# A change to a kernel

A Trainium2 kernel in raw Bass. Each change is traced through the code before it is run; then its result is given, and at the end why.

## The inputs

From the reference program:

~~~python
D_MODEL = 1024
BATCH = 1
SEQ = 256
DEPTH = 2
GRID_W = 64
CTX_LEN = 256
NORM_EPS = 1e-6
MLA_HEADS = 8
MLA_Q_RANK = 256
MLA_KV_RANK = 128
MLA_NOPE = 64
MLA_ROPE = 32
MLA_V = 64
MLA_WIDTH = MLA_HEADS * MLA_V
ROPE_BASE = 10000.0
Q_BLOCK = 128
POOL_WINDOWS = (2, 4, 8, 16)
POOL_WIDTH = 512
POOL_GROUP = POOL_WIDTH // len(POOL_WINDOWS)
GLA_HEADS = 4
GLA_DK = 64
GLA_DV = 128
GLA_KW = GLA_HEADS * GLA_DK
GLA_WIDTH = GLA_HEADS * GLA_DV
GLA_GATE_RANK = 16
GLA_TAU = 16.0
GLA_CHUNK = 64
N_BRANCH = 3
IN_NAMES = ('mla_q', 'mla_kv', 'mla_kr', 'mla_gate', 'pool_x', 'pool_gate',
            'gla_q', 'gla_k', 'gla_v', 'gla_af', 'gla_ab', 'gla_gate', 'merge')
IN_SIZES = (MLA_Q_RANK, MLA_KV_RANK, MLA_ROPE, MLA_WIDTH, POOL_WIDTH, POOL_WIDTH,
            GLA_KW, GLA_KW, GLA_WIDTH, GLA_GATE_RANK, GLA_GATE_RANK, GLA_WIDTH, N_BRANCH * D_MODEL)
D_IN = sum(IN_SIZES)
DEPTH_2 = 1
RWKV_WIDTH = D_MODEL // 2
RWKV_HEAD = 64
DECAY_RANK = 64
AAA_RANK = 64
def setup_inputs(seed=0):
    out = dict(first_inputs(seed))
    for name, value in second_inputs(seed + 1).items():
        if name != "x":
            out[name + "_2"] = value
    return out
def setup_inputs(seed=0):
    import zlib
    import numpy as np
    out = dict(_drawn_inputs(seed))
    spreads = {}
    factors = {'mla_q_norm': 8.0,
     'mla_kv_norm': 4.345,
     'gla_af_b': 3.654,
     'gla_ab_b': 3.695,
     'b_gate_2': 8.0,
     'rwkv_w2_2': 8.0,
     'rwkv_lnx_b_2': 4.798,
     's5_a_re_2': 200.0,
     's5_b_glu_2': 8.0,
     'ffn_conv_b_2': 3.582,
     's5_a_im_2': 36.768,
     's5_b_re_2': 50.632,
     's5_b_im_2': 51.384,
     's5_c_re_2': 50.936,
     's5_c_im_2': 50.888,
     's5_log_step_2': 39.232}
    for name, (base, spread) in spreads.items():
        noise = np.random.default_rng([zlib.crc32(name.encode()), seed]).standard_normal(out[name].shape)
        drawn = base * np.exp(spread * noise) if base else spread * noise
        out[name] = jnp.asarray(drawn.astype(out[name].dtype))
    for name, factor in factors.items():
        out[name] = (out[name] * factor).astype(out[name].dtype)
    return out
~~~

## The kernel

This version passes the check below. Parts that the changes do not touch are left out, as marked.

~~~python
from collections import namedtuple
from contextlib import ExitStack
import numpy as np
import concourse.bass as bass
from concourse import mybir
P = 128
D = 1024
KD = D // P
SEQ = 256
CTX = 256
TOK = SEQ + CTX
DEPTH = 2
HEADS, NOPE, ROPE, VDIM = 8, 64, 32, 64
QK = NOPE + ROPE
GRID_W = 64
ROPE_BASE = 10000.0
WINDOWS = (2, 4, 8, 16)
PAD = max(WINDOWS) // 2
# ... lines 19 to 25 left out
FF = 2816
FT = FF // P
# ... lines 28 to 33 left out
PANEL = 16
SLOTS = 5
# ... lines 36 to 41 left out
Stage = namedtuple("Stage", "tensor scalar vector gpsimd", defaults=(None, None, None, None))
Tile = namedtuple("Tile", "products scalar vector", defaults=(None, None))
def part(array, l, r0, nr, c0, nc, row=0, col=0):
    return Piece(array, (l, slice(r0, r0 + nr), slice(c0, c0 + nc)), False, row, col)
def tiles_of(array, l, rows, c0, cols):
    return [[part(array, l, k * P, P, c0 + m * P, P)] for m in range(cols // P) for k in range(rows // P)]
# ... lines 48 to 50 left out
def stream_plan():
    plan, order = {}, []
# ... lines 53 to 60 stand in the diff
              + rotated("w_in", l, k * P, IN_AT["mla_kr"], QK) for k in range(KD)]
        add(f"mla_in{l}", z("mla_q") + z("mla_kv") + kr + z("mla_gate"))
# ... lines 63 to 70 left out
        add(f"gla_in{l}", z("gla_q") + z("gla_k") + a + z("gla_gate"))
        add(f"gla_v{l}", [[part("w_in", l, k * P, P, IN_AT["gla_v"] + n * P, P)] for k in range(KD) for n in range(4)])
# ... lines 73 to 78 stand in the diff
                merge += tiles_of("w_in", l, D, IN_AT["merge"] + b * D + m * P, P) + tiles_of(name, l, 512, m * P, P)
        add(f"merge{l}", merge)
# ... lines 81 to 93 left out
    add("out2", tiles_of("w_out_2", 0, D, 0, D))
# ... lines 95 to 98 left out
    add("ff_down", tiles_of("ffn_w_down_2", 0, FF, 0, D))
    return plan, order
def vector_plan():
    at, src, n = {}, [], 0
    def add(name, array, l, cols):
        nonlocal n
        at[name] = (n, cols)
        src.append((n, cols, array, l))
        n += cols
# ... lines 108 to 123 left out
        at[name] = (n, cols)
        n += cols
    return at, src, n
def constant_plan():
# ... lines 128 to 137 left out
    half = ROPE // 2
    inv = np.float32(ROPE_BASE) ** (-np.arange(0, half, 2, dtype=np.float32) / np.float32(half))
# ... lines 140 to 143 left out
    rope = np.zeros((P, TOK), np.float32)
    rope[NOPE:QK, :SEQ], rope[NOPE:QK, SEQ:] = np.cos(ang).T, 1.0
# ... lines 146 to 152 stand in the diff
def build(nc, weights, vectors, constants, x_in, c_in, out):
    plan, order = stream_plan()
    vec_at, _, n_vec = vector_plan()
# ... lines 156 to 162 left out
    with ctx:
        def sb(name, cols):
            return ctx.enter_context(nc.sbuf_tensor(name, [P, cols], F32))
        def sem(name):
            return ctx.enter_context(nc.semaphore(name))
# ... lines 168 to 178 stand in the diff
            if kind not in shared_sems:
                shared_sems[kind] = [sem(kind), 0]
            shared_sems[kind][1] += n
            return shared_sems[kind][0], shared_sems[kind][1] - n
        def vec(name):
            return vec_sb[:, vec_at[name][0]:sum(vec_at[name])]
        def const(name):
            return const_sb[:, const_at[name][0]:sum(const_at[name])]
        def region(base, at, *dims):
            n = int(np.prod(dims))
            assert at + n <= base.shape[1], (at, n, base.shape)
            v = base[:, at:at + n]
            if len(dims) == 1:
                return v
            names = "abcd"[:len(dims)]
            return v.rearrange(f"p ({' '.join(names)}) -> p {' '.join(names)}",
                               **dict(zip(names[1:], dims[1:])))
# ... lines 196 to 201 left out
        def wide(a, n):
            k = len(a.shape)
            v = a.rearrange("p (a o) -> p a o", o=1) if k == 2 else a.rearrange("p a (b o) -> p a b o", o=1)
            return v.to_broadcast(list(a.shape) + [n])
        def each(a, n):
            return a.rearrange("p (o a) -> p o a", o=1).to_broadcast([a.shape[0], n, a.shape[1]])
# ... lines 208 to 214 left out
        steps = {}
# ... lines 216 to 218 left out
            def lhs(self, pe, i, cols=(0, P), n=1):
                p = i // PANEL
                assert p >= self.panel
                while self.panel < p:
                    self.panel += 1
                    pe.wait_ge(panel_loaded[self.panel % SLOTS], 16 * (self.panel // SLOTS + 1))
                at = ((p % SLOTS) * PANEL + i % PANEL) * P
                return panels[:, at + cols[0]:at + (n - 1) * P + cols[1]]
            def product(self, pe, o, lhsT, rhs, start=True, stop=True, signal=None):
                mm = pe.matmul(o, lhsT, rhs, start=start, stop=stop)
                if signal is not None:
                    mm.then_inc(signal, 1)
                elif self.freed < self.panel:
                    self.freed += 1
                    mm.then_inc(panel_used, 1)
        blocks = Blocks()
        stages = []
        def projection(name, tiles, bank0=0, banks=8, gpsimd=None):
# ... lines 237 to 241 left out
            def tensor(pe):
                for i, t in enumerate(tiles):
                    if i >= banks:
                        if n_act[i - banks]:
                            pe.wait_ge(by_act, a0 + n_act[i - banks])
                        if n_dve[i - banks]:
                            pe.wait_ge(by_dve, d0 + n_dve[i - banks])
# ... lines 249 to 254 left out
            def scalar(act):
                for i, t in enumerate(tiles):
                    if t.scalar is not None:
                        act.wait_ge(filled, f0 + i + 1)
                        t.scalar(act, ps[:, bank0 + i % banks, :]).then_inc(by_act, 1)
            def vector(dve):
                for i, t in enumerate(tiles):
                    if t.vector is not None:
                        dve.wait_ge(filled, f0 + i + 1)
                        t.vector(dve, ps[:, bank0 + i % banks, :]).then_inc(by_dve, 1)
            stages.append(Stage(tensor, scalar, vector, gpsimd))
        def chain(block0, rhs, n, rows=P, cols=(0, P)):
            return [((block0 + k, cols), r, rows, 0, n, k == 0, k == len(rhs) - 1) for k, r in enumerate(rhs)]
        def copied(dst, n, func=ACT.Copy, rows=P, **kw):
# ... lines 269 to 300 stand in the diff
        gains = [region(small, 168 + 16 * l, KD, 2) for l in range(DEPTH)]
        posts = [region(small, 200 + 16 * l, KD, 2) for l in range(DEPTH)]
        alpha = region(small, 232, 2, NCH)
# ... lines 304 to 366 stand in the diff
            by_dve, d0 = shared("serial_dve_took", len(tiles))
            def tensor(pe):
                for i, t in enumerate(tiles):
                    if i >= banks:
                        pe.wait_ge(by_dve, d0 + i - banks + 1)
                    for j, (lhsT, rhs, rows, c0, n, start, stop) in enumerate(t.products):
                        blocks.product(pe, ps[0:rows, i % banks, c0:c0 + n], blocks.lhs(pe, *lhsT), rhs, start, stop,
                                       filled if j == len(t.products) - 1 else None)
            def scalar(act):
                for i, t in enumerate(tiles):
                    act.wait_ge(filled, f0 + i + 1)
                    t.scalar(act, ps[:, i % banks, :]).then_inc(by_act, 1)
            def vector(dve):
                for i, t in enumerate(tiles):
                    dve.wait_ge(by_act, a0 + i + 1)
                    t.vector(dve, ps[:, i % banks, :]).then_inc(by_dve, 1)
            stages.append(Stage(tensor, scalar, vector, None))
        def level_update(name, tiles, per, gpsimd):
            filled, f0 = shared("level_filled", len(tiles))
            def tensor(pe):
                for i, t in enumerate(tiles):
                    for j, (lhsT, rhs, rows, c0, n, start, stop) in enumerate(t.products):
                        blocks.product(pe, ps[0:rows, i, c0:c0 + n], lhsT, rhs, start, stop,
                                       filled if j == len(t.products) - 1 else None)
            def vector(dve):
                for i, t in enumerate(tiles):
                    dve.wait_ge(filled, f0 + (i // per + 1) * per)
                    t.vector(dve, ps[:, i, :])
            stages.append(Stage(tensor, None, vector, gpsimd))
        def merge(name, block0, branches, h, merged, T, sig, tmp, bias=None):
# ... lines 397 to 414 left out
            def scalar(act):
                for i in range(KD * nb):
                    act.wait_ge(filled, f0 + 2 * i + 1)
                    if i >= 4:
                        act.wait_ge(mixed, m0 + i - 3)
                    col = i // nb + (i % nb) * KD
                    kw = {} if bias is None else dict(bias=bias[:, col:col + 1])
                    act.activation(sig[:, i % 4, :], ps[:, 2 * (i % 4), 0:T], ACT.Sigmoid, **kw).then_inc(gated, 1)
            def vector(dve):
                step = steps["dve"]
                for i in range(KD * nb):
# ... lines 426 to 430 left out
                    if b:
                        dve.wait_ge(mixed, m0 + i + 1)
                        step(dve.tensor_tensor(merged[:, m, :], merged[:, m, :], tmp, ALU.add))
# ... lines 434 to 450 stand in the diff
            k_rope, rope_tmp = room(TOK), room(2, TOK)
            q_h, k_h = room(HEADS, TQ), room(HEADS, TOK)
            v_t = room(4, 512)
            lat_sq, root, inverse = room(3 * TOK), room(2 * TOK), room(2 * TOK)
            b0 = plan[f"mla_in{l}"]
            rope = const("rope")
            def rotate(dst, T, tmp):
                def vector(dve, b):
                    dve.tensor_tensor(dst, b[NOPE:QK, 0:T], rope[NOPE:QK, 0:T], ALU.mult)
# ... lines 460 to 495 stand in the diff
            projection(f"mla_up{l}", tiles)
            room.at -= 3 * TOK + 4 * TOK
# ... lines 498 to 501 left out
            share = region(small, 308, 2, 2)
            items = [(hd, q0, 0 if q0 == 0 else SEQ) for hd in range(HEADS) for q0 in range(0, TQ, SEQ)]
            n_items = len(items)
            scored, topped, expd = sem(f"scored{l}"), sem(f"topped{l}"), sem(f"expd{l}")
            normed, turned = sem(f"normed{l}"), sem(f"turned{l}")
            turned_act, turned_dve = sem(f"turned_act{l}"), sem(f"turned_dve{l}")
            valued, gated = sem(f"valued{l}"), sem(f"y_gated{l}")
            scale = float(QK) ** -0.5
# ... lines 510 to 595 left out
            W = SEQ + 2 * PAD
# ... lines 597 to 606 left out
            b0 = plan[f"pool_in{l}"]
# ... lines 608 to 613 left out
            def windows(pool):
                step = steps["pool"]
                for g, w in enumerate(WINDOWS):
                    src, size, lo = padded[:, g, :, :], 1, 0
                    first = True
                    for n in range(g + 1):
                        dst = (sum_a, sum_b)[n % 2]
                        back, ahead = (1, 0) if first else (size // 2, size // 2)
                        lo, hi = lo + back, W - (lo + back)
# ... lines 623 to 630 stand in the diff
            tiles = []
# ... lines 632 to 640 left out
            v_filled = sem(f"gla_v_filled{l}")
            def v_tensor(pe):
                b0 = plan[f"gla_v{l}"]
# ... lines 644 to 665 left out
            for i in range(4):
                bias = vec(("af_b", "ab_b")[i // 2] + str(l))[:, i % 2:i % 2 + 1]
# ... lines 668 to 672 left out
            soft_done = sem(f"soft_done{l}")
            def decay_scalar(act):
                steps["act"](act.activation(soft, soft, ACT.Exp, scale=-1.0))
                act.activation(soft, soft, ACT.Ln, bias=1.0).then_inc(soft_done, 1)
            def decay_vector(dve):
                dve.wait_ge(soft_done, 1)
                steps["dve"](dve.tensor_tensor(log_a, log_a, soft, ALU.subtract))
# ... lines 680 to 685 stand in the diff
            q_pad, state = low(2, 2, TQ), low(2, 2, P)
# ... lines 687 to 693 stand in the diff
            def gla_after(dve):
                step = steps["dve"]
                flat = lambda a: a.rearrange("p h t -> p (h t)")
# ... lines 697 to 709 stand in the diff
            two = lambda a: a.rearrange("p (a c) o -> p a (c o)", a=2)
# ... lines 711 to 715 left out
            e_ready, e_done = sem(f"gla_e_ready{tag}"), sem(f"gla_e_done{tag}")
            def exp_vector(dve):
# ... lines 718 to 732 left out
                ins.then_inc(e_ready, 1)
# ... lines 734 to 738 left out
            def exp_scalar(act):
# ... lines 740 to 742 left out
                act.activation(e_pos, e_pos, ACT.Exp, scale=-1.0 / GLA_TAU).then_inc(e_done, 1)
            def exp_gpsimd(pool):
                if d:
                    pool.memset(attn, 0.0)
                else:
                    steps["pool"](pool.memset(attn, 0.0))
# ... lines 749 to 754 stand in the diff
                for tt in range(4):
                    for pair in range(2):
                        c0 = (tt % 2) * 256 + pair * P
                        mm = pe.transpose(ps[:, tt // 2, c0:c0 + P], k_dec[:, pair, tt * P:(tt + 1) * P], const("ident"))
                    if tt % 2:
                        mm.then_inc(k_turned, 1)
# ... lines 761 to 769 left out
            def intra_vector(dve):
                mask = each(const("upto" if d == 0 else "since").bitcast(U32), nt)
                for hd in range(4):
                    dve.wait_ge(s_filled, hd + 1)
                    dve.copy_predicated(attn[:, hd, :, :], mask, ps[:, 2 + hd, 0:TQ].rearrange("p (t n) -> p t n", n=P))
            stages.append(Stage(intra_tensor, intra_scalar, intra_vector, None))
            kv_filled, kv_taken = sem(f"gla_kv_filled{tag}"), sem(f"gla_kv_taken{tag}")
            carried = sem(f"gla_carried{tag}")
# ... lines 778 to 787 left out
            def state_vector(dve):
                n = 0
                for i, c in enumerate(visits[:-1]):
                    for pair in range(2):
# ... lines 792 to 805 left out
                        ins.then_inc(kv_taken, 1)
                        n += 1
            def state_scalar(act):
                n = 0
                for i, c in enumerate(visits[:-1]):
                    for pair in range(2):
                        act.wait_ge(kv_taken, n + 1)
                        act.activation(states[:, pair, visits[i + 1], :], state[:, i % 2, pair, :], ACT.Copy,
                                       scale=alpha[:, pair, c:c + 1]).then_inc(carried, 1)
# ... lines 815 to 817 left out
            for hd in range(4):
# ... lines 819 to 826 left out
                if d == 0:
                    tiles.append(Tile(products, copied(o_sum[:, hd, :], TQ)))
                else:
# ... lines 830 to 835 stand in the diff
        NC = T // CH
        PC = 4 * NC
        xS = xT[:, :, 0:T]
# ... lines 839 to 850 stand in the diff
        g_t, bonus, y_rw = room(4, T), room(4, T), room(4, T)
        r_pad, a_pad, k_pad, b_pad = [room(PC, 2, CH) for _ in range(4)]
# ... lines 853 to 861 left out
        tiles = []
# ... lines 863 to 867 left out
        shifted = sem("shifted")
# ... lines 869 to 883 left out
        room = Room(work, temp_at)
        lw, a_t, kk, k2, b_t, e_t, ex_t, tmp, root, inv = [room(4, T) for _ in range(10)]
        e1, e2, e3 = [room(4, T) for _ in range(3)]
        tiles = []
# ... lines 888 to 958 left out
        room = Room(work, temp_at)
# ... lines 960 to 963 left out
        def block_tiles(lhs, rhs, vector=None, scalar=None):
# ... lines 965 to 977 left out
        tiles = block_tiles(lambda i: pads(b_pad, i), lambda i: pads(a_pad, i), masked(ab, "before"))
        tiles += block_tiles(lambda i: pads(a_pad, i), lambda i: pads(b_pad, i), masked(inv_m, "level1_turned"))
        tiles += block_tiles(lambda i: pads(k_pad, i), lambda i: pads(a_pad, i), masked(ak, "before"))
# ... lines 981 to 986 left out
            dve.tensor_tensor(inv_t, inv_t, each(const("ident"), PC), ALU.add)
        def level_scalar(b):
            def gpsimd(pool):
                pool.tensor_tensor(level, ab, each(const(f"level{b}"), PC), ALU.mult)
# ... lines 991 to 1003 left out
        room = Room(work, temp_at)
        ab_, k_tok, inv_t_, b_tok, v_low, ak_ = [room(PC, P) for _ in range(6)]
# ... lines 1006 to 1035 left out
        tiles = []
# ... lines 1037 to 1131 left out
        tiles = [Tile([(y_bd[:, 8 * g + i, :], const("ident2"), P, i * CH, CH, True, True) for i in range(8)], None, y_out(g))
                 for g in range(2)]
# ... lines 1134 to 1217 left out
        tiles = []
# ... lines 1219 to 1229 left out
        def into_frame(eng, who):
            step, i = steps[who], own[who]
            tt = lambda o, a, b, op: eng.tensor_tensor(o[:, i, :], a[:, i, :], b[:, i, :], op)
# ... lines 1233 to 1238 left out
        def out_of_frame(eng, who):
            step, i = steps[who], own[who]
            tt = lambda o, a, b, op: eng.tensor_tensor(o[:, i, :], a[:, i, :], b[:, i, :], op)
# ... lines 1242 to 1282 left out
        tiles = []
# ... lines 1284 to 1292 left out
        projection("s5_glu", [Tile(chain(plan["s5_glu"] + 4 * m, [y_s5[:, k, :] for k in range(4)], T),
                                   copied(y_sig[:, m, :], T, ACT.Sigmoid, bias=vec("b_glu")[:, m:m + 1])) for m in range(4)])
        stages.append(Stage(None, None, lambda dve: dve.tensor_tensor(y_s5, y_s5, y_sig, ALU.mult), None))
# ... lines 1296 to 1304 stand in the diff
        gelu = room(2, T)
        up_filled, affine, convolved = sem("up_filled"), sem("affine"), sem("convolved")
        gelud, hidden_done = sem("gelud"), sem("hidden_done")
# ... lines 1308 to 1315 left out
        def up_scalar(act):
            for j in range(FT):
                for v in range(2):
# ... lines 1319 to 1322 left out
                    act.activation(conv[:, j % 2, v, :], ps[:, i % 8, 0:T], ACT.Identity, bias=vec("conv_b")[:, m:m + 1],
                                   scale=tap(2, m)).then_inc(affine, 1)
                act.wait_ge(convolved, 2 * j + 1)
                act.activation(gelu[:, j % 2, :], conv[:, j % 2, 0, :], ACT.Gelu_apprx_tanh).then_inc(gelud, 1)
        def up_vector(dve):
            step = steps["dve"]
            for j in range(FT):
                for v in range(2):
                    i, m = 2 * j + v, j + v * FT
                    dve.wait_ge(affine, i + 1)
# ... lines 1333 to 1335 left out
                                             ALU.add).then_inc(convolved, 1)
                dve.wait_ge(gelud, j + 1)
# ... lines 1338 to 1345 stand in the diff
        block = ctx.enter_context(nc.Block())
        @block.sync
# ... lines 1348 to 1353 stand in the diff
                n = PANEL * P
# ... lines 1355 to 1362 stand in the diff
        @block.tensor
        def _(pe):
# ... lines 1365 to 1369 left out
        def _(act):
# ... lines 1371 to 1376 left out
        def _(dve):
# ... lines 1378 to 1392 left out
    _, order = stream_plan()
# ... lines 1394 to 1402 left out
    for at, cols, array, l in sources:
        v[:, at:at + cols] = by_partition(inputs[array][l], cols)
    at, cols = vec_at["log_step"]
    v[:, at:at + cols] = by_partition(np.repeat(inputs["s5_log_step_2"][0], 64), cols)
    for name, array in (("c_re", "s5_c_re_2"), ("c_im", "s5_c_im_2")):
        at, cols = vec_at[name]
# ... lines 1409 to 1417 left out
    constants = np.ascontiguousarray(np.concatenate(list(constant_plan().values()), 1)).astype(np.float32)
# ... lines 1419 to 1430 left out
~~~

## The check

Each version is built for the chip and then run in the instruction-level simulator with its race detector on. The run must end, and the outputs must be finite and agree with the reference within bounds. A version can fail by a data race, a semaphore race, a deadlock, NaN or inf, wrong values, a read of memory that it has not written, or a refusal by the build. The simulator fills memory that was never written with NaN and refuses most reads of bytes that still belong to an earlier tile.

## Change 1, to the kernel above

~~~diff
--- before.py
+++ after.py
@@ -53,8 +53,9 @@
     def add(name, blocks):
         plan[name] = len(order)
         order.extend(blocks)
-    for l in range(DEPTH):
-        add(f"mod{l}", tiles_of("mod_w", l, D, 0, 3 * D))
+    def mod(l):
+        add(f"mod{l}", [[part("mod_w", l, k * P, P, n * 512 + q * P, P)] for n in range(6) for k in range(KD) for q in range(4)])
+    mod(0)
     for l in range(DEPTH):
         z = lambda name: tiles_of("w_in", l, D, IN_AT[name], IN_SIZES[name])
         kr = [[part("w_in", l, k * P, P, IN_AT["mla_kr"], ROPE, 0, NOPE)]
@@ -73,6 +74,8 @@
         add(f"pool_w{l}", [[Piece("pool_w", (l, g), False, 0, 0)] for g in range(len(WINDOWS))])
         add(f"gla_w{l}", [[part("gla_af_w2", l, 0, 16, m * P, P)] for m in range(2)]
             + [[part("gla_ab_w2", l, 0, 16, m * P, P, 16)] for m in range(2)])
+        if l + 1 < DEPTH:
+            mod(l + 1)
         merge = []
         for m in range(KD):
             for b, name in enumerate(("w_branch_mla", "w_branch_pool", "w_branch_gla")):
@@ -146,7 +149,8 @@
     rope[QK:, :SEQ] = (np.sin(ang) * sign).T
     t["rope"] = rope
     share = [1.0 / (np.clip(pos + w // 2, 0, SEQ) - np.clip(pos - w // 2, 0, SEQ)) for w in WINDOWS]
-    t["share"] = np.broadcast_to(f(np.concatenate(share))[None], (P, 4 * SEQ))
+    edges = [np.concatenate([a[:PAD], a[-PAD:]]) for a in share]
+    t["share"] = np.broadcast_to(f(np.concatenate(edges))[None], (P, 4 * 2 * PAD))
     t["carry"] = np.broadcast_to(f(np.arange(TOK) % CH != 0)[None], (P, TOK))
     t["step"] = np.broadcast_to(f(np.arange(SEQ))[None], (P, SEQ))
     return t
@@ -168,11 +172,11 @@
         panels = sb("panels", SLOTS * PANEL * P)
         vec_sb, const_sb = sb("vec_sb", n_vec), sb("const_sb", n_const)
         x_sb, h_sb, work = sb("x_sb", KD * TOK), sb("h_sb", KD * TOK), sb("work", WORK)
-        small = sb("small", 600)
+        small = sb("small", 1024)
         ps = ctx.enter_context(nc.psum_tensor("ps", [P, 8, 512], F32))
         panel_loaded = [sem(f"panel_loaded{i}") for i in range(SLOTS)]
         panel_used = sem("panel_used")
-        inputs_loaded, stage_done, out_stored = sem("inputs_loaded"), sem("stage_done"), sem("out_stored")
+        inputs_loaded, x_loaded, stage_done, out_stored = sem("inputs_loaded"), sem("x_loaded"), sem("stage_done"), sem("out_stored")
         dve_step, act_step, pool_step = sem("dve_step"), sem("act_step"), sem("pool_step")
         shared_sems = {}
         def shared(kind, n):
@@ -269,32 +273,28 @@
             return lambda act, b: act.activation(dst, b[0:rows, 0:n], func, **kw)
         def copied_dve(dst, n):
             return lambda dve, b: dve.tensor_copy(dst, b[:, 0:n])
-        def sums(name, squares, n, width, eps, root, inverse, lhsT="ones", after=None):
+        def sums(groups, root, inverse, after=None):
             (summed, s0), (rooted, r0) = shared("squares_summed", 1), shared("rooted", 1)
-            per = 512 // n
-            used = -(-len(squares) // per)
+            at = np.cumsum([0] + [n for _, n, _ in groups]).tolist()
             def tensor(pe):
-                for i, group in enumerate(squares):
-                    for k, s in enumerate(group):
-                        last = i == len(squares) - 1 and k == len(group) - 1
-                        blocks.product(pe, ps[:, i // per, (i % per) * n:(i % per + 1) * n], const(lhsT), s,
-                                       k == 0, k == len(group) - 1, summed if last else None)
+                for i, (squares, n, _) in enumerate(groups):
+                    for k, s in enumerate(squares):
+                        last = i == len(groups) - 1 and k == len(squares) - 1
+                        blocks.product(pe, ps[:, i, 0:n], const("ones"), s, k == 0, k == len(squares) - 1,
+                                       summed if last else None)
             def scalar(act):
                 act.wait_ge(summed, s0 + 1)
-                for b in range(used):
-                    m = min(512, len(squares) * n - b * 512)
-                    ins = act.activation(root[:, b * 512:b * 512 + m], ps[:, b, 0:m], ACT.Sqrt,
-                                         bias=eps_col[:, eps:eps + 1], scale=1.0 / width)
+                for i, (_, n, width) in enumerate(groups):
+                    ins = act.activation(root[:, at[i]:at[i + 1]], ps[:, i, 0:n], ACT.Sqrt, bias=eps_col[:, 0:1],
+                                         scale=1.0 / width)
                 ins.then_inc(rooted, 1)
             def vector(dve):
                 dve.wait_ge(rooted, r0 + 1)
-                m = len(squares) * n
-                steps["dve"](dve.reciprocal(inverse[:, 0:m], root[:, 0:m]))
+                steps["dve"](dve.reciprocal(inverse[:, 0:at[-1]], root[:, 0:at[-1]]))
                 if after is not None:
                     after(dve)
             stages.append(Stage(tensor, scalar, vector))
         eps_col = region(small, 0, 4)
-        EPS_NORM, EPS_LNX, EPS_NONE = 0, 1, 2
         c_sb = region(small, 4, KD, 2)
         silu_c = region(small, 20, KD, 2)
         mods = [region(small, 40 + 64 * l, 24, 2) for l in range(DEPTH)]
@@ -304,63 +304,151 @@
         alpha_arg = region(small, 250, 2, NCH)
         tail = region(small, 270, 2, NCH)
         def start_scalar(act):
-            act.wait_ge(inputs_loaded, 64)
+            act.wait_ge(inputs_loaded, 48)
             act.activation(silu_c, c_sb, ACT.Silu)
         def start_vector(dve):
             dve.memset(eps_col[:, 0:1], EPS)
             dve.memset(eps_col[:, 1:2], LNX_EPS)
             dve.memset(eps_col[:, 2:3], 0.0)
-            dve.wait_ge(inputs_loaded, 64)
+            dve.wait_ge(inputs_loaded, 48)
+            dve.wait_ge(x_loaded, 16)
         stages.append(Stage(None, start_scalar, start_vector, None))
-        mod_filled = sem("mod_filled")
-        def mod_tensor(pe):
-            for l in range(DEPTH):
-                for m in range(24):
+        mod_filled, mod_row, mod_used, mod_turned = sem("mod_filled"), sem("mod_row"), sem("mod_used"), sem("mod_turned")
+        row_sb = region(small, 512, 512)
+        MOD_CHUNKS = 6
+        def modulation(l, chunks):
+            def tensor(pe):
+                for n in chunks:
+                    i = l * MOD_CHUNKS + n
+                    if i:
+                        pe.wait_ge(mod_row, i)
                     for k in range(KD):
-                        w = blocks.lhs(pe, plan[f"mod{l}"] + m * KD + k)
-                        blocks.product(pe, ps[:, l, 2 * m:2 * m + 2], w, silu_c[:, k, :], k == 0, k == KD - 1,
-                                       mod_filled if m == 23 and k == KD - 1 else None)
-        def mod_vector(dve):
-            step = steps["dve"]
-            for l in range(DEPTH):
-                dve.wait_ge(mod_filled, l + 1)
-                step(dve.tensor_tensor(mods[l], ps[:, l, 0:48].rearrange("p (m c) -> p m c", c=2),
-                                       wide(vec(f"mod_b{l}"), 2), ALU.add))
-                dve.scalar_tensor_tensor(gains[l], mods[l][:, 8:16, :], 1.0, wide(vec(f"pre{l}"), 2), ALU.add, ALU.mult)
-                step(dve.tensor_tensor(posts[l], mods[l][:, 16:24, :], wide(vec(f"post{l}"), 2), ALU.mult))
-        stages.append(Stage(mod_tensor, None, mod_vector, None))
+                        w = blocks.lhs(pe, plan[f"mod{l}"] + (n * KD + k) * 4, (0, P), 4)
+                        blocks.product(pe, ps[0:2, 6, :], silu_c[:, k, :], w, k == 0, k == KD - 1,
+                                       mod_filled if k == KD - 1 else None)
+                    pe.wait_ge(mod_row, i + 1)
+                    if i:
+                        pe.wait_ge(mod_used, i)
+                    for q in range(4):
+                        mm = pe.transpose(ps[:, 7, 2 * q:2 * q + 2], row_sb[0:2, q * P:(q + 1) * P], const("ident")[0:2, 0:2])
+                    mm.then_inc(mod_turned, 1)
+            def scalar(act):
+                for n in chunks:
+                    i = l * MOD_CHUNKS + n
+                    act.wait_ge(mod_filled, i + 1)
+                    if i:
+                        act.wait_ge(mod_turned, i)
+                    act.activation(row_sb[0:2, :], ps[0:2, 6, :], ACT.Copy).then_inc(mod_row, 1)
+            def vector(dve):
+                step = steps["dve"]
+                for n in chunks:
+                    i = l * MOD_CHUNKS + n
+                    m = slice(4 * n, 4 * n + 4)
+                    dve.wait_ge(mod_turned, i + 1)
+                    ins = dve.tensor_tensor(mods[l][:, m, :], ps[:, 7, 0:8].rearrange("p (m c) -> p m c", c=2),
+                                            wide(vec(f"mod_b{l}")[:, m], 2), ALU.add)
+                    ins.then_inc(mod_used, 1)
+                    dve.wait_ge(mod_used, i + 1)
+                    m8 = slice(4 * n % 8, 4 * n % 8 + 4)
+                    if n // 2 == 1:
+                        step(dve.scalar_tensor_tensor(gains[l][:, m8, :], mods[l][:, m, :], 1.0,
+                                                      wide(vec(f"pre{l}")[:, m8], 2), ALU.add, ALU.mult))
+                    elif n // 2 == 2:
+                        step(dve.tensor_tensor(posts[l][:, m8, :], mods[l][:, m, :], wide(vec(f"post{l}")[:, m8], 2), ALU.mult))
+            return Stage(tensor, scalar, vector, None)
+        def fuse(*others):
+            parts = (stages.pop(),) + others
+            def both(name):
+                fs = [f for f in (p[name] for p in parts) if f is not None]
+                return (lambda eng: [f(eng) for f in fs]) if fs else None
+            stages.append(Stage(*(both(i) for i in range(4))))
         def squares_stage(dst, src):
             def scalar(act):
                 act.activation(dst, src, ACT.Square)
             stages.append(Stage(None, scalar, None, None))
-        def prenorm(name, T, x, h, affine):
-            sq = region(work, 0, KD, T)
-            root, inverse = region(work, KD * T, T), region(work, KD * T + 512, T)
-            squares_stage(sq, x)
-            def after(dve):
+        def scaled_by(gain):
+            def vector(dve, m, x, h, inverse):
+                return dve.scalar_tensor_tensor(h[:, m, :], x[:, m, :], gain[:, m:m + 1], inverse, ALU.mult, ALU.mult)
+            return vector, None
+        def modulated_by(l, spans):
+            def vector(dve, m, x, h, inverse):
+                for t0, n, c in spans:
+                    ins = dve.scalar_tensor_tensor(h[:, m, t0:t0 + n], x[:, m, t0:t0 + n], gains[l][:, m, c:c + 1],
+                                                   inverse[:, t0:t0 + n], ALU.mult, ALU.mult)
+                return ins
+            def scalar(act, m, h):
+                for t0, n, c in spans:
+                    act.activation(h[:, m, t0:t0 + n], h[:, m, t0:t0 + n], ACT.Identity, bias=mods[l][:, m, c:c + 1])
+            return vector, scalar
+        def norm(T, x, h, scale, at, add=None, ready=None):
+            sq, root, inverse = region(work, at, KD, T), region(work, at + KD * T, T), region(work, at + KD * T + T, T)
+            order = [5, 6, 7, 0, 1, 2, 3, 4]
+            (times, t0), (by_pool, p0), (by_dve, d0) = shared("o_times", KD), shared("x_pool_added", 3), shared("x_dve_added", 5)
+            (squared, q0), (summed, s0), (rooted, r0) = shared("x_squared", KD), shared("x_summed", 1), shared("x_rooted", 1)
+            scaled, c0 = shared("x_scaled", KD)
+            def tensor(pe):
+                for i, m in enumerate(order):
+                    pe.wait_ge(squared, q0 + i + 1)
+                    blocks.product(pe, ps[:, 0, 0:T], const("ones"), sq[:, m, :], i == 0, i == KD - 1,
+                                   summed if i == KD - 1 else None)
+            def scalar(act):
+                dve_first = [0, 1, 2, 3, 4, 5, 6, 7]
+                for i, m in enumerate(order):
+                    if add is not None:
+                        if i < 3:
+                            act.wait_ge(by_pool, p0 + i + 1)
+                        else:
+                            act.wait_ge(by_dve, d0 + i - 2)
+                    act.activation(sq[:, m, :], x[:, m, :], ACT.Square).then_inc(squared, 1)
+                act.wait_ge(summed, s0 + 1)
+                act.activation(root, ps[:, 0, 0:T], ACT.Sqrt, bias=eps_col[:, 0:1], scale=1.0 / D).then_inc(rooted, 1)
+                if scale[1] is not None:
+                    for m in range(KD):
+                        act.wait_ge(scaled, c0 + m + 1)
+                        scale[1](act, m, h)
+            def vector(dve):
                 step = steps["dve"]
-                step(dve.tensor_tensor(h, x, each(inverse, KD), ALU.mult))
-                affine(dve)
-            sums(name, [[sq[:, k, :] for k in range(KD)]], T, D, EPS_NORM, root, inverse, after=after)
-        def residual(name, block0, rhs, T, x, gain_cols, at):
+                if add is not None:
+                    o, inv = add
+                    for i, m in enumerate(order):
+                        dve.tensor_tensor(o[:, m, :], o[:, m, :], inv, ALU.mult).then_inc(times, 1)
+                        if i >= 4:
+                            j = order[i - 1]
+                            dve.wait_ge(times, t0 + i)
+                            dve.tensor_tensor(x[:, j, :], x[:, j, :], o[:, j, :], ALU.add).then_inc(by_dve, 1)
+                    dve.wait_ge(times, t0 + KD)
+                    dve.tensor_tensor(x[:, 4, :], x[:, 4, :], o[:, 4, :], ALU.add).then_inc(by_dve, 1)
+                dve.wait_ge(rooted, r0 + 1)
+                step(dve.reciprocal(inverse, root))
+                if ready is not None:
+                    ready(dve)
+                for m in range(KD):
+                    scale[0](dve, m, x, h, inverse).then_inc(scaled, 1)
+            def gpsimd(pool):
+                for i, m in enumerate(order[:3]):
+                    pool.wait_ge(times, t0 + i + 1)
+                    pool.tensor_tensor(x[:, m, :], x[:, m, :], add[0][:, m, :], ALU.add).then_inc(by_pool, 1)
+                    pool.wait_ge(by_pool, p0 + i + 1)
+            return Stage(tensor, scalar, vector, gpsimd if add is not None else None)
+        def residual(name, block0, rhs, T, gain_cols, at, last_x=None):
             o, sq = region(work, at, KD, T), region(work, at + KD * T, KD, T)
             root, inverse = region(work, at + 2 * KD * T, T), region(work, at + 2 * KD * T + T, T)
             kt = len(rhs)
-            tiles = []
-            for m in range(KD):
-                tiles.append(Tile(chain(block0 + m * kt, rhs, T),
-                                  lambda act, b, m=m: act.activation(sq[:, m, :], b[:, 0:T], ACT.Square),
-                                  lambda dve, b, m=m: dve.tensor_copy(o[:, m, :], b[:, 0:T])))
-            projection_serial(name, tiles)
+            def taken(m):
+                def scalar(act, b):
+                    act.activation(sq[:, m, :], b[:, 0:T], ACT.Square)
+                    for t0, n, gain in gain_cols:
+                        ins = act.activation(o[:, m, t0:t0 + n], b[:, t0:t0 + n], ACT.Copy, scale=gain(m))
+                    return ins
+                return scalar
+            projection(name, [Tile(chain(block0 + m * kt, rhs, T), taken(m)) for m in range(KD)])
             def after(dve):
-                step = steps["dve"]
-                for m in range(KD):
-                    for t0, n, gain in gain_cols:
-                        ins = dve.scalar_tensor_tensor(o[:, m, t0:t0 + n], o[:, m, t0:t0 + n], gain(m),
-                                                       inverse[:, t0:t0 + n], ALU.mult, ALU.mult)
-                step(ins)
-                dve.tensor_tensor(x, x, o, ALU.add)
-            sums(name + "_norm", [[sq[:, k, :] for k in range(KD)]], T, D, EPS_NORM, root, inverse, after=after)
+                for half in ((0, 4), (4, 8)):
+                    m = slice(*half)
+                    steps["dve"](dve.tensor_tensor(o[:, m, :], o[:, m, :], each(inverse, 4), ALU.mult))
+                    dve.tensor_tensor(last_x[:, m, :], last_x[:, m, :], o[:, m, :], ALU.add)
+            sums([([sq[:, k, :] for k in range(KD)], T, D)], root, inverse, after=None if last_x is None else after)
+            return o, inverse
         def projection_serial(name, tiles, banks=8):
             filled, f0 = shared("serial_filled", len(tiles))
             by_act, a0 = shared("serial_act_took", len(tiles))
@@ -434,17 +522,14 @@
             stages.append(Stage(tensor, scalar, vector, None))
         xT = region(x_sb, 0, KD, TOK)
         hT = region(h_sb, 0, KD, TOK)
+        spans = [(0, SEQ, 0), (SEQ, CTX, 1)]
         def trunk(l):
             TQ = TOK if l < DEPTH - 1 else SEQ
-            spans = [(0, SEQ, 0), (SEQ, CTX, 1)]
             h = [hT[:, k, :] for k in range(KD)]
             hq = [hT[:, k, 0:TQ] for k in range(KD)]
-            def modulate(dve):
-                for k in range(KD):
-                    for t0, n, c in spans:
-                        dve.tensor_scalar(hT[:, k, t0:t0 + n], hT[:, k, t0:t0 + n], gains[l][:, k, c:c + 1],
-                                          mods[l][:, k, c:c + 1], ALU.mult, ALU.add)
-            prenorm(f"pre{l}", TOK, xT, hT, modulate)
+            if l == 0:
+                stages.append(modulation(0, range(MOD_CHUNKS)))
+                stages.append(norm(TOK, xT, hT, modulated_by(0, spans), 0))
             room = Room(work)
             y_mla = room(4, TQ)
             zq, zkv = room(2, TQ), room(1, TOK)
@@ -460,36 +545,39 @@
                     steps["dve"](dve.tensor_tensor(tmp[NOPE:QK, 0:T], b[QK:P, 0:T], rope[QK:P, 0:T], ALU.mult))
                     return dve.tensor_tensor(dst, dst, tmp[NOPE:QK, 0:T], ALU.add)
                 return vector
-            tiles = [Tile(chain(b0 + 8 * m, hq, TQ), None, copied_dve(zq[:, m, :], TQ)) for m in range(2)]
-            tiles += [Tile(chain(b0 + 16, h, TOK), None, copied_dve(zkv[:, 0, :], TOK)),
+            def latent(z, square, n):
+                def scalar(act, b):
+                    act.activation(z, b[:, 0:n], ACT.Copy)
+                    return act.activation(square, b[:, 0:n], ACT.Square)
+                return scalar
+            tiles = [Tile(chain(b0 + 8 * m, hq, TQ), latent(zq[:, m, :], lat_sq[:, m * TQ:(m + 1) * TQ], TQ)) for m in range(2)]
+            tiles += [Tile(chain(b0 + 16, h, TOK), latent(zkv[:, 0, :], lat_sq[:, 2 * TQ:2 * TQ + TOK], TOK)),
                       Tile(chain(b0 + 24, h, TOK), None, rotate(k_rope[NOPE:QK, :], TOK, rope_tmp[:, 0, :]))]
             tiles += [Tile(chain(b0 + 32 + 8 * m, hq, TQ), copied(y_mla[:, m, :], TQ, ACT.Silu)) for m in range(4)]
             projection(f"mla_in{l}", tiles)
-            def latent_vector(dve):
-                dve.tensor_tensor(region(lat_sq, 0, 2, TQ), zq, zq, ALU.mult)
-                dve.tensor_tensor(lat_sq[:, 2 * TQ:2 * TQ + TOK], zkv[:, 0, :], zkv[:, 0, :], ALU.mult)
-            def latent_gpsimd(pool):
-                pool.tensor_copy(k_h[NOPE:QK, :, :], each(k_rope[NOPE:QK, :], HEADS))
-            stages.append(Stage(None, None, latent_vector, latent_gpsimd))
-            def q_after(dve):
+            def latent_after(dve):
                 for m in range(2):
                     dve.scalar_tensor_tensor(zq[:, m, :], zq[:, m, :], vec(f"q_norm{l}")[:, m:m + 1], inverse[:, 0:TQ],
                                              ALU.mult, ALU.mult)
-            sums(f"q_norm{l}", [[lat_sq[:, 0:TQ], lat_sq[:, TQ:2 * TQ]]], TQ, 256, EPS_NORM, root, inverse, after=q_after)
-            def kv_after(dve):
-                dve.scalar_tensor_tensor(zkv[:, 0, :], zkv[:, 0, :], vec(f"kv_norm{l}"), inverse[:, 0:TOK],
+                dve.scalar_tensor_tensor(zkv[:, 0, :], zkv[:, 0, :], vec(f"kv_norm{l}"), inverse[:, TQ:TQ + TOK],
                                          ALU.mult, ALU.mult)
-            sums(f"kv_norm{l}", [[lat_sq[:, 2 * TQ:2 * TQ + TOK]]], TOK, 128, EPS_NORM, root, inverse, after=kv_after)
+            sums([([lat_sq[:, 0:TQ], lat_sq[:, TQ:2 * TQ]], TQ, 256), ([lat_sq[:, 2 * TQ:2 * TQ + TOK]], TOK, 128)],
+                 root, inverse, after=latent_after)
             b0 = plan[f"mla_up{l}"]
             tiles = []
             for hd in range(HEADS):
                 tiles.append(Tile(chain(b0 + 2 * hd, [zq[:, 0, :], zq[:, 1, :]], TQ),
                                   copied(q_h[0:NOPE, hd, :], TQ, rows=NOPE),
                                   rotate(q_h[NOPE:QK, hd, :], TQ, rope_tmp[:, hd % 2, :])))
+            def key_head(hd):
+                def scalar(act, b):
+                    act.activation(k_h[NOPE:QK, hd, :], k_rope[NOPE:QK, :], ACT.Copy)
+                    return act.activation(k_h[0:NOPE, hd, :], b[0:NOPE, 0:TOK], ACT.Copy)
+                return scalar
             for hd in range(HEADS):
                 c0 = NOPE * (hd % 2)
                 tiles.append(Tile(chain(b0 + 16 + hd // 2, [zkv[:, 0, :]], TOK, NOPE, (c0, c0 + NOPE)),
-                                  copied(k_h[0:NOPE, hd, :], TOK, rows=NOPE)))
+                                  key_head(hd)))
             for tt in range(4):
                 tiles.append(Tile([(zkv[:, 0, tt * P:(tt + 1) * P], (b0 + 20, (0, P), 4), P, 0, 512, True, True)],
                                   None, copied_dve(v_t[:, tt, :], 512)))
@@ -623,8 +711,12 @@
                         step(pool.tensor_tensor(dst[:, :, lo:hi], src[:, :, lo - back:hi - back],
                                                 src[:, :, lo + ahead:hi + ahead], ALU.add))
                         src, size, first = dst, size * 2, False
-                    step(pool.tensor_tensor(pooled[:, g, :, :], src[:, :, PAD:PAD + SEQ],
-                                            each(const("share")[:, g * SEQ:(g + 1) * SEQ], ns), ALU.mult))
+                    step(pool.tensor_scalar(pooled[:, g, :, PAD:SEQ - PAD], src[:, :, 2 * PAD:SEQ], 1.0 / w, 0.0,
+                                            ALU.mult, ALU.add))
+                    for t0, e in ((0, 0), (SEQ - PAD, PAD)):
+                        share = const("share")[:, 2 * g * PAD + e:2 * g * PAD + e + PAD]
+                        step(pool.tensor_tensor(pooled[:, g, :, t0:t0 + PAD], src[:, :, PAD + t0:2 * PAD + t0],
+                                                each(share, ns), ALU.mult))
                     step(pool.tensor_tensor(pooled[:, g, :, :], pooled[:, g, :, :], padded[:, g, :, PAD:PAD + SEQ],
                                             ALU.subtract))
             b0 = plan[f"gla_in{l}"]
@@ -680,6 +772,7 @@
                 for i in range(4):
                     dve.tensor_tensor_scan(summed[:, i, :], const("carry"), log_a[:, i, :], 0.0, ALU.mult, ALU.add)
             stages.append(Stage(None, decay_scalar, decay_vector, None))
+            fill(l, 0, 1)
             low = Room(work, free_at)
             e_pos, e_neg = low(2, TOK), low(2, TOK)
             k_dec, k_tok = low(2, TOK), low(4, 256)
@@ -687,7 +780,7 @@
             attn, states, o_sum = room(4, TQ // P, P), room(2, NCH, P), room(4, TQ)
             assert low.at <= room.at - 3 * 4 * TOK, "the direction's buffers reach into the decays"
             for d in range(2):
-                gla_direction(f"{l}{d}", d, TQ, gq, gk, gv, log_a, summed, e_pos, e_neg, q_pad, k_dec, k_tok, attn,
+                gla_direction(l, f"{l}{d}", d, TQ, gq, gk, gv, log_a, summed, e_pos, e_neg, q_pad, k_dec, k_tok, attn,
                               state, states, o_sum)
             sq = region(work, free_at, 4, TQ)
             squares_stage(sq, o_sum)
@@ -697,13 +790,19 @@
                 step(dve.scalar_tensor_tensor(flat(o_sum), flat(o_sum), vec(f"gla_norm{l}"), ginv, ALU.mult, ALU.mult))
                 dve.tensor_tensor(y_gla, y_gla, o_sum, ALU.mult)
             groot, ginv = region(work, free_at + 4 * TQ, 4 * TQ), region(work, free_at + 8 * TQ, 4 * TQ)
-            sums(f"gla_norm{l}", [[sq[:, hd, :]] for hd in range(4)], TQ, P, EPS_NORM, groot, ginv, after=gla_after)
+            sums([([sq[:, hd, :]], TQ, P) for hd in range(4)], groot, ginv, after=gla_after)
+            fill(l, 3, 6)
             room = Room(work, merge_at)
             merged, sig, tmp = room(KD, TQ), room(4, TQ), room(TQ)
             merge(f"merge{l}", plan[f"merge{l}"], [y_mla, y_pool, y_gla], hT, merged, TQ, sig, tmp)
-            residual(f"out{l}", plan[f"out{l}"], [merged[:, k, :] for k in range(KD)], TQ, xT[:, :, 0:TQ],
-                     [(t0, n, lambda m, c=c: posts[l][:, m, c:c + 1]) for t0, n, c in spans if t0 < TQ], room.at)
-        def gla_direction(tag, d, TQ, gq, gk, gv, log_a, summed, e_pos, e_neg, q_pad, k_dec, k_tok, attn, state,
+            at = room.at if l == 0 else 18000
+            o, inverse_o = residual(f"out{l}", plan[f"out{l}"], [merged[:, k, :] for k in range(KD)], TQ,
+                                    [(t0, n, lambda m, c=c: posts[l][:, m, c:c + 1]) for t0, n, c in spans if t0 < TQ], at)
+            last = l == DEPTH - 1
+            stages.append(norm(TQ, xT[:, :, 0:TQ], region(h_sb, 0, KD, TQ),
+                               scaled_by(vec("mix_pre")) if last else modulated_by(l + 1, spans),
+                               at + 2 * KD * TQ + 2 * TQ if last else 0, add=(o, inverse_o)))
+        def gla_direction(l, tag, d, TQ, gq, gk, gv, log_a, summed, e_pos, e_neg, q_pad, k_dec, k_tok, attn, state,
                           states, o_sum):
             visits = [4, 5, 6, 7, 0, 1, 2, 3] if d == 0 else list(range(NCH - 1, -1, -1))
             by_chunk = summed[:, 2 * d:2 * d + 2, :].rearrange("p a (c t) -> p (a c) t", t=CH)
@@ -749,6 +848,7 @@
                     steps["pool"](pool.memset(q_pad[0:64, :, 1, :], 0.0))
                     pool.memset(q_pad[64:P, :, 0, :], 0.0)
             stages.append(Stage(None, exp_scalar, exp_vector, exp_gpsimd))
+            fill(l, 1 + d, 2 + d)
             nt = TQ // P
             k_turned, s_filled = sem(f"gla_k_turned{tag}"), sem(f"gla_s_filled{tag}")
             def intra_tensor(pe):
@@ -830,6 +930,9 @@
                     tiles.append(Tile(products, None, lambda dve, b, hd=hd: dve.tensor_tensor(
                         o_sum[:, hd, :], o_sum[:, hd, :], b[:, 0:TQ], ALU.add)))
             projection(f"gla_o{tag}", tiles)
+        def fill(l, n0, n1):
+            if l + 1 < DEPTH:
+                fuse(modulation(l + 1, range(n0, n1)))
         for l in range(DEPTH):
             trunk(l)
         T = SEQ
@@ -839,12 +942,6 @@
         h2 = region(h_sb, 0, KD, T)
         hk = [h2[:, k, :] for k in range(KD)]
         spare = Room(h_sb, KD * T)
-        def scaled(gain):
-            def affine(dve):
-                for k in range(KD):
-                    dve.tensor_scalar(h2[:, k, :], h2[:, k, :], gain[:, k:k + 1], None, ALU.mult)
-            return affine
-        prenorm("mix_pre", T, xS, h2, scaled(vec("mix_pre")))
         room = Room(work)
         mixed_p = room(14, T)
         r_t, k_t, v_t = mixed_p[:, 0:4, :], mixed_p[:, 4:8, :], mixed_p[:, 8:12, :]
@@ -1296,9 +1393,9 @@
         room = Room(work)
         merged, sig, tmp2 = room(KD, T), room(4, T), room(T)
         merge("merge2", plan["merge2"], [y_rw, y_s5], h2, merged, T, sig, tmp2, bias=vec("b_gate"))
-        residual("out2", plan["out2"], [merged[:, k, :] for k in range(KD)], T, xS,
-                 [(0, T, lambda m: vec("mix_post")[:, m:m + 1])], 14 * T + 12 * T)
-        prenorm("ffn_pre", T, xS, h2, scaled(vec("ffn_pre")))
+        o2, inverse2 = residual("out2", plan["out2"], [merged[:, k, :] for k in range(KD)], T,
+                                [(0, T, lambda m: vec("mix_post")[:, m:m + 1])], 14 * T + 12 * T)
+        stages.append(norm(T, xS, h2, scaled_by(vec("ffn_pre")), 0, add=(o2, inverse2)))
         room = Room(work, 8192)
         hidden = room(FT, T)
         conv = room(2, 2, T)
@@ -1338,8 +1435,8 @@
                 dve.wait_ge(convolved, 2 * j + 2)
                 dve.tensor_tensor(hidden[:, j, :], gelu[:, j % 2, :], conv[:, j % 2, 1, :], ALU.mult).then_inc(hidden_done, 1)
         stages.append(Stage(up_tensor, up_scalar, up_vector, None))
-        residual("ff_down", plan["ff_down"], [hidden[:, j, :] for j in range(FT)], T, xS,
-                 [(0, T, lambda m: vec("ffn_post")[:, m:m + 1])], 16384)
+        residual("ff_down", plan["ff_down"], [hidden[:, j, :] for j in range(FT)], T,
+                 [(0, T, lambda m: vec("ffn_post")[:, m:m + 1])], 16384, last_x=xS)
         def rejoin(eng, n):
             eng.drain().then_inc(stage_done, 1)
             eng.wait_ge(stage_done, 4 * n)
@@ -1348,6 +1445,7 @@
         def _(sp):
             sp.dma_start(c_sb, c_in.rearrange("p (k c) -> p k c", c=2)).then_inc(inputs_loaded, 16)
             sp.dma_start(vec_sb[:, :], vectors).then_inc(inputs_loaded, 16)
+            sp.dma_start(const_sb[:, :], constants).then_inc(inputs_loaded, 16)
             for i in range(n_panels):
                 if i >= SLOTS:
                     sp.wait_ge(panel_used, i - SLOTS + 1)
@@ -1355,8 +1453,7 @@
                 s = i % SLOTS
                 sp.dma_start(panels[:, s * n:(s + 1) * n], weights[i]).then_inc(panel_loaded[s], 16)
                 if i == SLOTS - 1:
-                    sp.dma_start(x_sb[:, :], x_in).then_inc(inputs_loaded, 16)
-                    sp.dma_start(const_sb[:, :], constants).then_inc(inputs_loaded, 16)
+                    sp.dma_start(x_sb[:, :], x_in).then_inc(x_loaded, 16)
             sp.wait_ge(stage_done, 4 * len(stages))
             sp.dma_start(out, xS).then_inc(out_stored, 16)
             sp.wait_ge(out_stored, 16)
~~~

### Trace

1. Hunks in the diff's order.
   - Plan: `mod(l)` blocks are reordered as n, k, q. `mod(1)` moves to before `merge0`.
   - Constants: `share` shrinks from 4·256 to 4·16 columns.
   - Allocation: `small` grows from 600 to 1024 columns, and semaphore `x_loaded` is added.
   - `sums`: takes groups, with one bank per group.
   - Start and modulation: waits of 48 on `inputs_loaded`, `row_sb` at 512, banks 6 and 7, semaphores `mod_row`, `mod_used`, `mod_turned`, and a `fuse` helper.
   - `norm`: replaces `prenorm`. It uses shared semaphores `o_times`, `x_pool_added`, `x_dve_added`, `x_squared`, `x_summed`, `x_rooted`, `x_scaled`, and bank 0.
   - `residual`: evacuates on the Scalar engine and returns `o, inverse`.
   - Trunk: `latent`, `key_head`, joint latent sums.
   - Pooling: interior scaled by 1/w, edges by `share`.
   - GLA: `fill` calls fuse modulation of the next layer. The trunk end is `norm(..., add=(o, inverse_o))`.
   - Second block: `mix_pre` norm merged into the trunk end, residuals changed, `last_x=xS` at the end.
   - Sync: `const_sb` is loaded early, and `x_in` signals `x_loaded`.

2. Start. Three DMAs (c, vectors, constants) each add 16 to `inputs_loaded`, which gives 48. Both waits ask for 48, so all three have landed. `x_loaded` reaches 16 and the Vector engine waits for 16. The x DMA is issued after panel 4, and panels 0 to 4 need no `panel_used`. The stage join (`eng.wait_ge(stage_done, 4 * n)`) then covers the other engines. This closes.

3. Modulation, layer 0.
   - Chunk 0 (i=0): eight products go into `ps[0:2, 6, :]`, and the last one raises `mod_filled` to 1. The Scalar engine copies to `row_sb` and `mod_row` is 1. PE passes `mod_row>=1` and transposes into bank 7, so `mod_turned` is 1. Vector reads bank 7 and `mod_used` is 1.
   - Chunk 1 (i=1): PE waits `mod_row>=1` before refilling bank 6, Scalar waits `mod_turned>=1` before overwriting `row_sb`, and PE waits `mod_used>=1` before rewriting bank 7.
   - Last chunk (i=5): the same waits with 5, and final counts of 6.
   - Are the gains read too early? `dve.wait_ge(mod_used, i + 1)` stands between the write of `mods` and its read. Closed.
   - Is the output legal? A 512-column fp32 row fills one bank, which the Trainium skill states as the limit for one matmul. The operands are SBUF fp32.

4. Does a four-block weight slice stay in one panel? For `mod0`, the start is (n·8+k)·4, a multiple of 4, and PANEL is 16, so it does. `mod(1)` starts after plans partly left out; that alignment cannot be formed from the printed lines.

5. First `norm`, called in `trunk(0)` as `norm(TOK, xT, hT, modulated_by(0, spans), 0)`, so `add=None`. Squares run in order 5,6,7,0..4, and `squared` goes 1..8. PE waits 1..8 and raises `summed` to 1. Scalar writes root and `rooted` becomes 1. Vector inverts through `step`, then scales m=0..7, with `scaled` 1..8. Scalar waits `c0 + m + 1` before adding the bias to h. `scaled` is raised on the second span's instruction, and the Vector queue is strict FIFO. These counts close.

6. What do the other three shared counters become in that call? The line `(times, t0), (by_pool, p0), (by_dve, d0) = shared("o_times", KD), shared("x_pool_added", 3), shared("x_dve_added", 5)` runs whatever `add` is. `shared` does `shared_sems[kind][1] += n` and returns that total minus n. After the first call the bookkeeping holds 8, 3 and 5. The only increments of `times` and `by_dve` stand under `if add is not None:`. The Pool function is replaced by None through `gpsimd if add is not None else None`. So the three real semaphores stay at 0.

7. Latent stages before the next `norm`. The z copy and the square both read the bank on Scalar, and the returned second instruction carries the increment. `root` needs TQ+TOK = 1024 columns and has 2·TOK = 1024. `key_head` reads `k_rope`, which Vector wrote in the earlier `mla_in` stage. It closes.

8. Pooling, g=0: the interior has 256−16 = 240 columns, and source 16:256 also has 240. The edges are t0=0 (source 8:16) and t0=248 (source 256:264). The `share` slice, 2·g·8+e to 2·g·8+e+8, reaches at most 64, equal to its width. Each write goes through `step`. It closes.

9. Fused chunks for layer 1: chunk 0 gives i=6, waiting `mod_row>=6`, which the six layer-0 chunks supplied. Chunks 1, 2 and 3 to 5 follow in order. The `sums` stage for GLA uses banks 0 to 3, and modulation uses 6 and 7. `row_sb` ends at 1024, the width of `small`. There is no overlap in the printed regions.

10. Residual of layer 0: every `taken(m)` writes both `sq` and `o` on Scalar and returns the last copy. `sums` with `after=None` writes `inverse` and joins. Its data is ready for the following stage.

11. Second `norm`, at the end of `trunk(0)`, has `add=(o, inverse_o)`. It gets t0=8, p0=3, d0=5 by the arithmetic of step 6, while the real values are 0.
    - Vector, i=0..3: four multiplies, and `times` rises to 4. At i=4 a fifth multiply gives 5. Then `dve.wait_ge(times, t0 + i)` asks for 8+4 = 12.
    - Who else raises `times`? Only this loop, on this same engine, after the wait. The value stays at 5.
    - Pool: `pool.wait_ge(times, t0 + i + 1)` asks for 9 at i=0 and stays blocked.
    - Scalar: `act.wait_ge(by_pool, p0 + i + 1)` asks for 4, and Pool never raises it.
    - PE: waits `squared>=q0+1` = 9 with 8 reached. All four compute engines stop.
    Could anything between the stages add the missing counts? The increments of these semaphores are all printed inside `norm`, and `shared` keeps its own base for each kind.

12. Remaining places, briefly. The later norms inherit the same offset of 8, 3 and 5 and are not reached. SBUF growth is 424 columns in `small`, against 960 columns fewer in `share`, so space falls. The `last_x` halves multiply through `steps["dve"]` before the add, so that order holds.

13. Weighing: no earlier printed stage shows an unordered access. The first norm reserves counts on three semaphores that it never raises, and the second norm then waits for 12 with 5 reachable. That holds on every schedule, independent of data or timing. The unseen panel alignment of `mod(1)` is only a possibility. The forecast is a hang at the norm that closes `trunk(0)`.

Verdict before the run: it deadlocks (chance of passing: 3 in 100).

### Result

The version deadlocked.

~~~text
DeadlockException: Deadlock detected!
simulate(): machine quiescent with 62 timeline(s) still parked — deadlock:
  core 0 I-1832: parked on SemWait { wait: SyncWait { sync_type: semaphore, id: 120, ant_name: Some("x_squared"), wait_mode: sem_ge_imm, wait_value: Some(9), wait_reg: None }, receive_overhead_ns: 29 }
  core 0 I-186: parked on SemWait { wait: SyncWait { sync_type: semaphore, id: 105, ant_name: Some("panel_used"), wait_mode: sem_ge_imm, wait_value: Some(63), wait_reg: None }, receive_overhead_ns: 0 }
  core 0 I-5223: parked on SemWait { wait: SyncWait { sync_type: semaphore, id: 118, ant_name: Some("x_pool_added"), wait_mode: sem_ge_imm, wait_value: Some(4), wait_reg: None }, receive_overhead_ns: 8 }
[cut]
~~~

## Trying a fix

Step 11 found this fault, on the base counts of step 6. The message's `x_squared` wait for 9 is the Tensor engine's first wait in the second `norm`, and `x_pool_added` for 4 is the Scalar engine's. `panel_used` at 63 is the weight loader waiting behind them.

~~~diff
--- before.py
+++ after.py
@@ -384,5 +384,6 @@
             sq, root, inverse = region(work, at, KD, T), region(work, at + KD * T, T), region(work, at + KD * T + T, T)
             order = [5, 6, 7, 0, 1, 2, 3, 4]
-            (times, t0), (by_pool, p0), (by_dve, d0) = shared("o_times", KD), shared("x_pool_added", 3), shared("x_dve_added", 5)
+            if add is not None:
+                (times, t0), (by_pool, p0), (by_dve, d0) = shared("o_times", KD), shared("x_pool_added", 3), shared("x_dve_added", 5)
             (squared, q0), (summed, s0), (rooted, r0) = shared("x_squared", KD), shared("x_summed", 1), shared("x_rooted", 1)
             scaled, c0 = shared("x_scaled", KD)
~~~

The first `norm` now reserves nothing on the three semaphores, so the second starts from 0, 0 and 0 and each later one from 8, 3 and 5 more, all of which are raised. Every use of the names stands under `add is not None` or in the Pool function returned only then. What remains is what the hang hid: the buffers of the later norms and the left-out lines between them. Chance of passing: 83 in 100.

The patched version passed the check.

The run confirms the cause: with the reservation under `if add is not None:`, every wait is met and the outputs agree with the reference. The patched version was not run on a chip. The patch cures the fault, adds no wait and gives up no part of the change. The printed lines show no second place to mend. The pass also covers the `mod(1)` panels and later norms that the forecast left open, in this check only.

## Why change 1 failed

The rule comes from the code: `shared` hands out a base on the promise that the caller raises the semaphore by the count it reserved, so a call that skips the increments must reserve nothing. Before the change, both `prenorm` and `residual` went through `sums`, whose two reservations were raised on every call. A chip would hang too, since the waits cannot be met on any schedule; the Trainium skill, "Debugging Trainium Hangs", lists unsatisfiable semaphore waits as a cause. On a chip it was not run.

The trace in hindsight. The forecast of a deadlock was right. Steps 6 and 11 decided it, and they hold. Of the four waits in step 11, the printed part of the message shows those of Scalar and PE; those of Vector and Pool on `o_times` follow from the code. Step 4 left the panel alignment of `mod(1)` open because the deciding lines are left out; the patched version keeps that layout and passed, which settles it for the check. Steps 7 to 9 rest on printed regions only.

To carry over. When a helper that reserves counts on a shared semaphore gains an optional path, check that each call reserves exactly the count that it raises wherever a later call waits from that base, by carrying the base into the next call and comparing it with the real value.
